# A change to a kernel

A Trainium2 kernel in raw Bass. Each change is traced through the code before it is run; then its result is given, and at the end why.

## The inputs

From the reference program:

~~~python
D_MODEL = 2048
BATCH = 1
SEQ = 256
DEPTH = 1
CTX_LEN = 256
GRID_W = 64
HEAD_DIM = 128
ATT_W = (3 * D_MODEL) // 4
N_Q_HEADS = ATT_W // HEAD_DIM
N_KV_HEADS = 4
Q_PER_KV = N_Q_HEADS // N_KV_HEADS
KV_W = N_KV_HEADS * HEAD_DIM
FNET_W = D_MODEL // 4
N_FNET_GROUPS = 4
FNET_GROUP = FNET_W // N_FNET_GROUPS
ROPE_THETA = 10000.0
ROPE_AXIS_DIM = HEAD_DIM // 2
ROPE_NFREQ = ROPE_AXIS_DIM // 2
Q_BLOCK = 128
EPS = 1e-6
OFF_Q = 0
OFF_K = OFF_Q + ATT_W
OFF_V = OFF_K + KV_W
OFF_ZA = OFF_V + KV_W
OFF_UB = OFF_ZA + ATT_W
OFF_ZB = OFF_UB + FNET_W
OFF_GA = OFF_ZB + FNET_W
OFF_GB = OFF_GA + D_MODEL
IN_W = OFF_GB + D_MODEL
R_ZA = 0
R_UB = OFF_UB - OFF_ZA
R_ZB = OFF_ZB - OFF_ZA
R_GA = OFF_GA - OFF_ZA
R_GB = OFF_GB - OFF_ZA
DEPTH_2 = 2
N_MIXERS = 2
N_SSD_LAYERS = (DEPTH_2 + 1) // 2
N_DSA_LAYERS = DEPTH_2 // 2
DN_ALPHA = (2.0 * DEPTH_2) ** 0.25
DN_BETA = (8.0 * DEPTH_2) ** -0.25
LN_EPS = 1e-5
RMS_EPS = 1e-6
SSD_EXPAND = 2
SSD_D_INNER = SSD_EXPAND * D_MODEL
def setup_inputs(seed=0):
    out = dict(first_inputs(seed))
    for name, value in second_inputs(seed + 1).items():
        if name != "x":
            out[name + "_2"] = value
    return out
def setup_inputs(seed=0):
    import zlib
    import numpy as np
    out = dict(_drawn_inputs(seed))
    spreads = {}
    factors = {'ctx': 3.193,
     'b_ada': 7.295,
     'norm_g': 8.0,
     'q_norm_g': 8.0,
     'k_norm_g': 8.0,
     'final_g': 4.876,
     'ssd_conv_b_2': 5.303,
     'ssd_d_skip_2': 25.742,
     'ssd_norm_g_2': 7.802,
     'dsa_q_norm_g_2': 8.0,
     'dsa_kv_norm_g_2': 8.0}
    for name, (base, spread) in spreads.items():
        noise = np.random.default_rng([zlib.crc32(name.encode()), seed]).standard_normal(out[name].shape)
        drawn = base * np.exp(spread * noise) if base else spread * noise
        out[name] = __import__('jax').numpy.asarray(drawn.astype(out[name].dtype))
    for name, factor in factors.items():
        out[name] = (out[name] * factor).astype(out[name].dtype)
    return out
~~~

## The kernel

This version passes the check below. Parts that the changes do not touch are left out, as marked.

~~~python
from contextlib import ExitStack
import numpy as np
import concourse.bass as bass
from concourse import mybir
F32 = mybir.dt.float32
F32R = mybir.dt.float32r
ALU = mybir.AluOpType
ACT = mybir.ActivationFunctionType
AX_X = mybir.AxisListType.X
ds = bass.ds
P = 128
L = 256
TT = L // P
D = 2048
KD = D // P
CB = 512
EPS = 1e-6
LN_EPS = 1e-5
ROPE_STEPS = 68
HQ, HKV, DH = 12, 4, 128
ATT_SCALE = DH ** -0.5
COL_Q, COL_K, COL_V, COL_ZA, COL_UB, COL_ZB, COL_GA, COL_GB = 0, 1536, 2048, 2560, 4096, 4608, 5120, 7168
# ... lines 23 to 33 left out
T_UNSEEN = T_NEG + 128
T_SEL = T_UNSEEN + 128
# ... lines 36 to 39 left out
T_W = T_DFTC + 256
T_TX = T_ROPE
V_BADA = 0
V_NORM = 48
# ... lines 44 to 49 left out
V_W = 374
RAW = 4
SPLIT = 4
HI2 = 4096
LO = 8192
LO2 = 12288
SPARE = 14336
ZS = LO
# ... lines 58 to 63 stand in the diff
    t[:, T_ID:T_ID + 128] = np.eye(P)
    tri = (i[:, None] <= i[None, :]).astype(np.float32)
    t[:, T_TRI:T_TRI + 384] = np.concatenate([tri, np.ones((P, P)), tri], 1)
    t[:, T_NEG:T_NEG + 128] = np.where(i[None, :] > i[:, None], NEG, 0.0)
    t[:, T_UNSEEN:T_UNSEEN + 128] = np.where(i[None, :] > i[:, None], UNSEEN, 0.0)
    for r in range(4):
        t[r, T_SEL + r % 2] = 1.0
# ... lines 71 to 76 left out
        for tt in range(TT):
# ... lines 78 to 88 left out
        t[:, o + 256:o + 512] = np.sin(th[k * P:(k + 1) * P])
    th = 2 * np.pi * ((i[:, None] * i[None, :]) % P) / P
    ortho = (L * P) ** -0.5
# ... lines 92 to 105 stand in the diff
    blocks("out", 4, 4)
    blocks("ssd_x", 8, 4)
    blocks("ssd_bc", 4, 4)
    blocks("ssd_z", 1, 4)
    blocks("ssd_zo", 7, 8)
    blocks("ssd_out", 4, 1)
    blocks("lat_q", 1, 4)
    blocks("lat_kv", 1, 4, 1, 336)
    blocks("lat_gate0", 2, 4)
    blocks("idx_q", 2, 1)
    blocks("lat_gate", 6, 4)
    for b in range(8):
        tiles.append(("head_q", b, 0, 1, CB))
        tiles.append(("head_kv", b, 0, 4, CB))
    blocks("lat_out", 4, 8)
# ... lines 121 to 138 stand in the diff
        if isinstance(i, int):
            return f(n + step * i)
        return f(n) + i * (f(n + step) - f(n))
    def width(unit):
        return TILES[unit // 2][4]
    BLOCKS = []
    for seg, _, _, _, _ in TILES:
        if seg == "ssd_zo" and all(seg != s for s, _ in BLOCKS):
# ... lines 147 to 153 stand in the diff
                    seg == "in" and b in (1, 5, 6, 7, 8, 9))
                BLOCKS.append((seg, "act" if scalar else "dve"))
    BI = {}
    for n, (seg, _) in enumerate(BLOCKS):
        BI.setdefault(seg, n)
    Z_FREED = sum(1 for seg, who in BLOCKS[:BI["ssd_z"]] if who == "act")
    OUT_FREED = sum(1 for seg, who in BLOCKS[:BI["ssd_z"]] if who == "dve")
# ... lines 161 to 164 left out
    def freed_count(engine, n):
        return sum(1 for _, who in BLOCKS[:n + 1] if who == engine)
    def freed(seg, b=0):
        n = BI[seg]
        if isinstance(b, int):
# ... lines 170 to 177 stand in the diff
        def sem(name):
            return ctx.enter_context(nc.semaphore(name))
        base = (nc.sbuf_base + 31) // 32 * 32
        at = base
        raw = nc.alloc_sbuf_tensor_at("raw", [P, RAW, 4, CB], F32, offset=at)
        at += RAW * 4 * CB * 4
        w_hi = nc.alloc_sbuf_tensor_at("w_hi", [P, SPLIT, 2, CB], F32R, offset=at)
        at += SPLIT * 2 * CB * 4
        w_lo = nc.alloc_sbuf_tensor_at("w_lo", [P, SPLIT, 2, CB], F32R, offset=at)
        at += SPLIT * 2 * CB * 4
        act = nc.alloc_sbuf_tensor_at("act", [P, 2, KD, L], F32R, offset=at)
        actf = nc.alloc_sbuf_tensor_at("actf", [P, 2 * KD * L], F32, offset=at)
        at += 2 * KD * L * 4
        gated = nc.alloc_sbuf_tensor_at("gated", [P, 2, 32, L], F32R, offset=at)
        gatedf = nc.alloc_sbuf_tensor_at("gatedf", [P, 2 * 32 * L], F32, offset=at)
# ... lines 193 to 196 left out
        side = nc.alloc_sbuf_tensor_at("side", [P, 4096], F32, offset=at)
        at += 4096 * 4
        tables = nc.alloc_sbuf_tensor_at("tables", [P, T_W], F32, offset=at)
        at += (T_W * 4 + 31) // 32 * 32
        vec = nc.alloc_sbuf_tensor_at("vec", [P, V_W], F32, offset=at)
# ... lines 202 to 206 left out
        mod = nc.alloc_sbuf_tensor_at("mod", [P, 4, KD], F32, offset=at)
        at += 64 * 4
        sm = nc.alloc_sbuf_tensor_at("sm", [P, 96], F32, offset=at)
        at += 96 * 4
        arena = ctx.enter_context(nc.sbuf_tensor("arena", [P, (at - nc.sbuf_base) // 4], F32))
        ident = tables[:, T_ID:T_ID + 128]
        tx = tables[:, T_TX:T_TX + 1792]
        dtf = gatedf[:, EX:EX + 1792]
        ps = ctx.enter_context(nc.psum_tensor("ps", [P, 8, 512], F32))
        raw_landed = [sem(f"raw_landed{s}") for s in range(RAW)]
# ... lines 217 to 228 stand in the diff
                cols = [COL_K, COL_V, COL_Q, COL_Q + 512, COL_Q + 1024,
                        COL_ZA, COL_ZA + 512, COL_ZA + 1024, COL_ZB, COL_UB]
                return [(0, 4, rows(a["w_in"], k0, cols[b]))]
            if seg in ("gate_a", "gate_b") and j % 3 == 2:
                k0 = 1024 * (seg == "gate_b") + 512 * (j // 3)
                return [(0, 4, rows(a["w_ada"], k0, b * CB + 2 * D))]
            if seg in ("gate_a", "gate_b"):
# ... lines 236 to 270 left out
        def each(engine, turns, body):
            body(0)
            if turns > 1:
                with engine.Fori(1, turns) as i:
                    body(i)
        def last_apart(engine, seg, turns, body):
            after = max(n for n, t in enumerate(TILES) if t[0] == seg) + 1
# ... lines 278 to 297 left out
        S = {n: sem(n) for n in names}
        block = ctx.enter_context(nc.Block())
        @block.sync
# ... lines 301 to 308 stand in the diff
                n0 = FIRST[seg]
                def two(i):
                    for k in range(2):
# ... lines 312 to 319 stand in the diff
            segment("proj", 4, 4)
            segment("out", 4, 4)
            segment("ssd_x", 4, 8)
            segment("ssd_bc", 4, 4)
            for n in range(FIRST["ssd_z"], FIRST["ssd_zo"]):
# ... lines 325 to 331 stand in the diff
                n0 = FIRST["ssd_zo"]
                for j in range(4):
                    load(n0 + j, i, i, 8)
                for t in range(4):
                    out_tile(n0 + 4 + t, i, t, i, 8)
            each(sp, 7, scan_loads)
# ... lines 338 to 349 left out
        def _(e):
            def split(u, i=0, step=0):
                t, h = u // 2, u % 2
                w = width(u)
                if h == 0:
                    e.wait_ge(raw_landed[t % RAW], linear(landed, t, step // 2, i))
                if nth(u) >= SPLIT:
                    e.wait_ge(units_used, linear(lambda v: nth(v) - SPLIT + 1, u, step, i))
                e.activation(w_hi[:, nth(u) % SPLIT, :, :w], raw[:, t % RAW, 2 * h:2 * h + 2, :w],
# ... lines 359 to 365 stand in the diff
            def segment(seg, per, nblocks, epilogue):
                u0 = 2 * FIRST[seg]
                def two(i):
                    for k in range(2):
                        splits(u0 + (k * per * 2) + 4, 2 * per, i, 4 * per)
                        epilogue(2 * i + k, k)
                last_apart(e, seg, nblocks // 2, two)
            def root(out_, in_, ready, value, done):
                e.wait_ge(ready, value)
                e.activation(out_, in_, ACT.Sqrt).then_inc(done, 1)
            vr = side
            n = 0
            def small(dst, src):
                e.dma_start(dst, src).then_inc(S["small_loaded"], 16)
# ... lines 380 to 393 left out
            def rows_in(dst, src):
                e.dma_start(dst, src).then_inc(S["rows_in"], 16)
# ... lines 396 to 399 left out
            rows_in(tables[:, P:T_W], a["tables"][:, P:T_W])
            cols = gated[:, 1, 16:24, :].rearrange("p a b -> p (a b)").rearrange("p (k m) -> p k m", m=P)
            e.wait_ge(S["vec_ready"], 1)
            e.wait_ge(S["c_zero"], 1)
            e.activation(sm[:, 0:32], vec[:, V_C:V_C + 32], ACT.Silu).then_inc(S["silu_c"], 1)
            e.wait_ge(S["silu_c"], 1)
            e.activation(cols[:, :, 0:2], sm[:, 0:32].rearrange("p (j k) -> p k j", j=2),
# ... lines 407 to 443 stand in the diff
                    for tt in range(4 if b == 0 else 2):
                        bank = tt if b == 0 else (0 if b % 2 == 0 else 2) + tt
                        if nrope >= 2:
                            e.wait_ge(S["ss_ready"], nrope - 1)
                        e.activation(side[:, (nrope % 2) * 512:(nrope % 2) * 512 + 512], ps[:, bank, :],
                                     ACT.Square).then_inc(S["sq_ready"], 1)
# ... lines 450 to 453 left out
                elif b == 1:
                    for tt in range(4):
                        e.activation(gatedf[:, LO2 + 2048 + tt * 512:LO2 + 2560 + tt * 512], ps[:, 4 + tt, :],
                                     ACT.Copy).then_inc(act_freed if tt == 3 else S["half_read"], 1)
# ... lines 458 to 461 left out
            for kv in range(HKV):
                e.wait_ge(S["k_turned"], kv + 1)
                e.activation(side[:, kv * 512:(kv + 1) * 512], ps[:, 4 + kv, :], ACT.Copy).then_inc(S["kt_ready"], 1)
# ... lines 465 to 467 left out
            def kv_turn(kv):
# ... lines 469 to 480 left out
                def turn(j):
                    e.wait_ge(S["probs_turned"], 3 * kv + j + 1)
                    e.activation(pt.rearrange("p (b c) -> p b c", b=2), ps[:, 6:8, :], ACT.Copy).then_inc(S["pt_ready"], 1)
                def high(j):
                    e.wait_ge(S["o_gated"], 3 * kv + j + 1)
                    fixed()
                    e.activation(gated[:, 0, ds(3 * kv + j, 1), :],
                                 t0[:, (j % 2) * 256:(j % 2) * 256 + 256].unsqueeze(1), ACT.Copy).then_inc(S["o_hi"], 1)
                e.wait_ge(S["qt_turned"], kv + 1)
                e.activation(qt[:, 0:512], ps[:, 3, :], ACT.Copy).then_inc(S["qt_ready"], 1)
                e.activation(qt[:, 512:768], ps[:, 2, 0:256], ACT.Copy).then_inc(S["qt_ready"], 1)
# ... lines 492 to 506 left out
                e.wait_ge(units_used, ready("in", 6) + 8 * kv)
                for n in range(2):
                    done = act_freed if n == 1 else S["half_read"]
                    if isinstance(kv, int) and kv == 3:
                        e.activation(gatedf[:, HI2 + 3072 + n * 512:HI2 + 3584 + n * 512], ps[:, n, :],
                                     ACT.Copy).then_inc(done, 1)
# ... lines 513 to 609 left out
            def differences(g, lo, n):
# ... lines 611 to 614 left out
                for m in range(lo, lo + n):
# ... lines 616 to 618 left out
                    ins = e.activation(ex[:, o:o + w], rb[:, h * 256 + tt * 128:h * 256 + 256], ACT.Relu,
                                       scale=-1.0, bias=sm[:, 76 + tt * 8 + h:77 + tt * 8 + h])
                    if m % 8 == 7:
                        ins.then_inc(S["diff_ready"], 1)
            def decay(g, n):
                e.wait_ge(S["diff_ready"], 2 * g + n + 1)
                part = ex[:, n * 1536:(n + 1) * 1536]
# ... lines 626 to 636 left out
            def y_scale(g):
                e.wait_ge(S["y_step"], 4 * g + 4)
                for n in range(2):
                    part = tx[:, n * 512:(n + 1) * 512]
                    e.activation(part, part, ACT.Copy, scale=sm[:, 44 + n:45 + n]).then_inc(S["y_ready"], 1)
            def y_high(g, o=0):
                e.wait_ge(S["g_staged"], g + 1)
                for c in range(4):
                    if c % 2 == 0:
                        e.wait_ge(S["y_turned"], 2 * g + 1 + c // 2)
                    e.activation(gated[:, 0, o + c, :], ps[:, 6 + c // 2, (c % 2) * 256:(c % 2) * 256 + 256], ACT.Copy,
                                 scale=sm[:, 72 + c:73 + c]).then_inc(S["y_hi"], 1)
# ... lines 649 to 796 left out
            def heads_turn(t, k, ahead, i, softmax=True, project=True):
# ... lines 798 to 806 left out
                def turn(h):
                    if softmax:
                        e.wait_ge(S["hs_turned"], 4 * (t - 1) + h + 1)
                        e.activation(actf[:, 6912 + (h % 2) * 384:7296 + (h % 2) * 384], ps[:, 6, 0:384],
                                     ACT.Copy).then_inc(S["hs_pt"], 1)
                def high(h):
                    if softmax:
# ... lines 814 to 817 left out
                        e.activation(gated[:, 0, ds(n, 1), :], actf[:, o:o + 256].unsqueeze(1),
                                     ACT.Copy).then_inc(S["ho_hi"], 1)
                def read(part, bank, name):
                    if project:
                        w = actf[:, k * 3072 + part * 1024:k * 3072 + (part + 1) * 1024]
                        e.wait_ge(units_used, nth(2 * FIRST["head_q"]) + 2 + part + 4 * t)
                        e.activation(w.rearrange("p (b c) -> p b c", b=2), ps[:, bank:bank + 2, :],
                                     ACT.Copy, scale=1.0 if part else ATT_SCALE).then_inc(S[name], 1)
# ... lines 826 to 864 left out
        def _(e):
            def split(u, i=0, step=0):
                t, h = u // 2, u % 2
                w, slot = width(u), nth(u) % SPLIT
                e.wait_ge(hi_done, linear(lambda v: nth(v) + 1, u, step, i))
                e.tensor_tensor(w_lo[:, slot, :, :w], raw[:, t % RAW, 2 * h:2 * h + 2, :w],
                                w_hi[:, slot, :, :w].bitcast(F32), ALU.subtract).then_inc(lo_done, 1)
            def gate_sum(u, i, step):
                t, h = u // 2, u % 2
                seg, b, j, _, _ = TILES[t]
                row = 8 * (seg == "gate_b") + 4 * (j // 3) + 2 * h
# ... lines 876 to 896 stand in the diff
                def two(i):
                    for k in range(2):
                        splits(u0 + (k * per * 2) + 4, 2 * per, i, 4 * per)
                        epilogue(2 * i + k, k)
                last_apart(e, seg, nblocks // 2, two)
            def mean_root_rstd(n, ss_sem, ss_value, size, mean, root, done, eps=EPS):
                e.wait_ge(ss_sem, ss_value)
                e.tensor_scalar(sm[:, 36:36 + n], sm[:, 32:32 + n], 1.0 / size, eps, ALU.mult, ALU.add).then_inc(mean, 1)
                e.wait_ge(root, 1)
                e.reciprocal(sm[:, 44:44 + n], sm[:, 40:40 + n]).then_inc(done, 1)
            cols = gated[:, 1, 16:24, :].rearrange("p a b -> p (a b)").rearrange("p (k m) -> p k m", m=P)
# ... lines 908 to 910 left out
            e.memset(cols.bitcast(F32), 0.0).then_inc(S["c_zero"], 1)
            e.wait_ge(S["vec_turned"], 1)
            e.tensor_copy(vec[:, :], ps[:, 4, 0:V_W]).then_inc(S["vec_ready"], 1)
            e.wait_ge(S["silu_c"], 1)
            e.wait_ge(S["c_hi"], 1)
# ... lines 916 to 943 stand in the diff
                    o = SPARE + v * 1024 + c * 256
                    t = (HI2 if v else LO) + (4 * q + c) * 256
# ... lines 946 to 959 stand in the diff
                steps += 1
                ins.then_inc(S["rope_step"], 1)
            def settle():
# ... lines 963 to 969 stand in the diff
                        bank = tt if b == 0 else (0 if b % 2 == 0 else 2) + tt
                        src = ps[:, bank, :].rearrange("p (h d) -> p h d", d=DH)
                        if b == 0:
                            dst = gatedf[:, LO2 + tt * 512:LO2 + (tt + 1) * 512]
                        else:
                            dst = gatedf[:, HI2 + tt * 1536 + (b - 2) * 512:HI2 + tt * 1536 + (b - 1) * 512]
                        heads = dst.rearrange("p (h d) -> p h d", d=DH)
# ... lines 977 to 982 left out
                        e.tensor_scalar(sm[:, 48:52], sm[:, 32:36], 1.0 / DH, EPS, ALU.mult, ALU.add).then_inc(S["ss_ready"], 1)
# ... lines 984 to 987 left out
                        if tt == (3 if b == 0 else 1):
                            ins.then_inc(dve_freed, 1)
                            e.wait_ge(dve_freed, freed("in", b))
# ... lines 991 to 1013 left out
            def kv_turn(kv):
# ... lines 1015 to 1025 left out
                def norm(j):
# ... lines 1027 to 1031 left out
                    e.tensor_tensor(v, v, sm[:, 62:64].unsqueeze(2).to_broadcast([P, 2, 512]), ALU.mult).then_inc(S["probs_ready"], 1)
# ... lines 1033 to 1127 left out
            def conv(nb, ch0):
                def go(b, k):
# ... lines 1130 to 1132 left out
                    for s in range(4):
                        for fc in range(4):
                            ch = 4 * b + ch0 + fc
                            o = (fc % 2) * 256
                            src = ps[:, 2 * k + fc // 2, o:o + 256]
# ... lines 1138 to 1256 left out
            def scan_turn(g, i):
                def ahead(m, n=1):
                    splits(ZO + m, n, i, 16)
                def add(t):
# ... lines 1261 to 1353 left out
            for c in range(6):
                bank, o = (4 + c // 2, (c % 2) * 256) if c < 4 else (6, (c - 4) * 256)
                gain = V_QN + c if c < 4 else V_KVN + c - 4
                dst = tx[:, c * 256:(c + 1) * 256] if c < 4 else t0[:, (c - 4) * 256:(c - 3) * 256]
# ... lines 1358 to 1485 left out
            add = residual("lat_out", "half_read")
# ... lines 1487 to 1492 left out
        def _(e):
            def fixed():
                e.wait_ge(S["small_loaded"], 16 * 13)
            def bc(dst, src, done):
                e.dma_start(dst, src.partition_broadcast(P)).then_inc(done, 16)
# ... lines 1498 to 1509 left out
            e.wait_ge(act_freed, freed("in", 1))
# ... lines 1511 to 1515 left out
            e.wait_ge(dve_freed, freed("out", 3))
# ... lines 1517 to 1529 left out
            def stage_scan(g):
# ... lines 1531 to 1542 left out
                e.tensor_copy(sm[:, 72:76], vec[:, ds(4 * g + V_SSDG, 4)]).then_inc(S["g_staged"], 1)
# ... lines 1544 to 1548 left out
            e.wait_ge(units_used, nth(2 * FIRST["lat_out"]))
            bc(side[:, 0:D], a["ln_g_2"][1, :], S["fin_rows"])
            bc(side[:, D:2 * D], a["ln_b_2"][1, :], S["fin_rows"])
# ... lines 1552 to 1554 left out
                e.dma_start(o_v[:, :, q * 512:(q + 1) * 512], x[:, :, q * 512:(q + 1) * 512]).then_inc(S["stored"], 16)
            e.wait_ge(S["stored"], 64)
# ... lines 1557 to 1563 stand in the diff
            def tokens_out(banks, left, kc, slot, c, first, last, w=CB):
                for bank, (hi, lo) in zip(banks, left):
                    e.matmul(ps[:, bank, :w], hi, w_hi[:, slot, c, :w], start=first, stop=False)
                    e.matmul(ps[:, bank, :w], hi, w_lo[:, slot, c, :w], start=False, stop=False)
                    ins = e.matmul(ps[:, bank, :w], lo, w_hi[:, slot, c, :w], start=False, stop=last)
                return ins
            def features_out(bank, hi, lo, slot, c, first, last):
# ... lines 1571 to 1578 left out
            def tok(src, kc, tt):
                return src[:, 0, kc, tt * P:(tt + 1) * P], src[:, 1, kc, tt * P:(tt + 1) * P]
            def gemm(u0, n, src, bank, by_token, i=0, step=0, w=CB, kc0=0, starts=True, ends=True, after=None):
                for m in range(n):
                    def body(c, slot, m=m):
                        kc = kc0 + 2 * m + c
                        if after is not None and kc % 4 == 0:
                            e.wait_ge(after, kc // 4 + 1)
                        first, last = starts and m == 0 and c == 0, ends and m == n - 1 and c == 1
                        if by_token:
                            return tokens_out((bank, bank + 1), (tok(src, kc, 0), tok(src, kc, 1)), kc, slot, c, first, last, w)
                        return features_out(bank, src[:, 0, kc, :], src[:, 1, kc, :], slot, c, first, last)
                    unit(u0 + m, i, step, body)
            def pair_free(n, i=0):
                for sem_, who in ((act_freed, "act"), (dve_freed, "dve")):
                    if n >= 2 and isinstance(i, int) and freed_count(who, n + 2 * i - 2):
                        e.wait_ge(sem_, freed_count(who, n + 2 * i - 2))
            def segment(seg, per, nblocks, body):
                n0 = BI[seg]
                who = BLOCKS[n0][1]
                mine = act_freed if who == "act" else dve_freed
                other, its = (dve_freed, "dve") if who == "act" else (act_freed, "act")
                pair_free(n0)
                def two(i):
                    for k in range(2):
                        done = freed_count(who, n0 - 1) - 1 + k
                        if done >= 0:
                            e.wait_ge(mine, done + 2 * i)
                        if k == 1 and freed_count(its, n0 - 1):
                            e.wait_ge(other, freed_count(its, n0 - 1))
                        body(2 * i + k, k, i, 2 * FIRST[seg] + 2 * per * k, 4 * per)
                each(e, nblocks // 2, two)
            def turn4(src_at, q, b):
                for c in range(4):
                    for tt in range(2):
                        ins = e.transpose(ps[:, b + c // 2, (c % 2) * 256 + tt * P:(c % 2) * 256 + (tt + 1) * P],
                                          src_at(4 * q + c, tt), ident)
                return ins
            e.wait_ge(S["small_loaded"], 16 * 13)
            o = 0
            for n, rows in enumerate((102, 96, 96, 80)):
                ins = e.transpose(ps[:, 4, o:o + rows], t0[0:rows, n * P:(n + 1) * P], ident[0:rows, 0:rows])
# ... lines 1621 to 1676 stand in the diff
                    continue
                if b < 4:
                    e.wait_ge(dve_freed, freed("in", 0))
                else:
                    pair_free(BI["in"] + b)
                gemm(u0, 8, act, 2 * (b % 2), b < 5)
            e.wait_ge(S["rope_step"], ROPE_STEPS)
            e.wait_ge(act_freed, freed("in", 1))
# ... lines 1685 to 1687 left out
                    ins = e.transpose(ps[:, 4 + kv, tt * P:(tt + 1) * P], gatedf[:, o:o + P], ident)
                ins.then_inc(S["k_turned"], 1)
# ... lines 1690 to 1696 stand in the diff
                def product(m):
                    if isinstance(kv, int):
# ... lines 1699 to 1730 left out
                if isinstance(kv, int) and kv == 0:
                    e.wait_ge(act_freed, freed("in", 5))
# ... lines 1733 to 1740 left out
                e.wait_ge(act_freed, freed("in", 5) + kv)
# ... lines 1742 to 1760 left out
            e.wait_ge(act_freed, freed("in", 9))
# ... lines 1762 to 1831 left out
            def x_block(b, k, i, u0, step):
                first = k == 0 and isinstance(i, int)
                after = S["x2_lo"] if first else None
# ... lines 1835 to 1888 left out
            def out_tile(t, g, u0, i, step, high=0, low=YL):
                n = 4 * g + t
                e.wait_ge(dve_freed, out_freed(n - 2))
                bank = 2 * (t % 2)
                for m in range(2):
                    def body(c, slot, m=m):
                        kc = 2 * m + c
                        left = [(gated[:, 0, high + kc, tt * P:(tt + 1) * P],
                                 gated[:, 1, low + kc, tt * P:(tt + 1) * P]) for tt in range(2)]
                        return tokens_out((bank, bank + 1), left, kc, slot, c, kc == 0, kc == 3)
# ... lines 1899 to 1954 left out
            for h in range(16):
# ... lines 1956 to 1959 left out
                bank = 4 + h % 4
# ... lines 1961 to 2069 left out
~~~

## The check

Each version is built for the chip and then run in the instruction-level simulator with its race detector on. The run must end, and the outputs must be finite and agree with the reference within bounds. A version can fail by a data race, a semaphore race, a deadlock, NaN or inf, wrong values, a read of memory that it has not written, or a refusal by the build. The simulator fills memory that was never written with NaN and refuses most reads of bytes that still belong to an earlier tile.

## Change 1, to the kernel above

~~~diff
--- before.py
+++ after.py
@@ -58,6 +58,7 @@
 EX = LO + 2048
 RB = LO + 5120
 YL = 28
+ROWS = 7168
 def make_tables():
     t = np.zeros((P, T_W), np.float32)
     i = np.arange(P)
@@ -92,14 +93,22 @@
     t[:, T_DFTC:T_DFTC + 128] = np.cos(th) * ortho
     t[:, T_DFTC + 128:T_DFTC + 256] = -np.sin(th) * ortho
     return t
+ADA_ORDER = (0, 4, 1, 5, 2, 6, 3, 7)
+ADA_KEYS = ((), (), (), (), (0,), (1,), (), (2, 3))
 def tile_list():
     tiles = []
     def blocks(seg, n, per, dmas=1, width=CB):
         for b in range(n):
             for j in range(per):
                 tiles.append((seg, b, j, dmas, width))
-    blocks("ada", 8, 4)
-    blocks("in", 10, 4)
+    for b, after in zip(ADA_ORDER, ADA_KEYS):
+        for j in range(4):
+            tiles.append(("ada", b, j, 1, CB))
+        for j in after:
+            tiles.append(("key", 0, j, 1, CB))
+    for b in range(1, 10):
+        for j in range(4):
+            tiles.append(("in", b, j, 1, CB))
     blocks("gate_a", 4, 6)
     blocks("gate_b", 4, 6)
     blocks("proj", 4, 4)
@@ -121,18 +130,23 @@
     return tiles
 def by_vector(tile):
     return tile[0] in ("gate_a", "gate_b") and tile[2] % 3 == 2
+def unsplit(tile):
+    return tile[0] == "ada" and tile[2] == 3
 def build(nc, a, out, acs_dram):
     TILES = tile_list()
     NU = 2 * len(TILES)
     FIRST = {}
     for n, t in enumerate(TILES):
         FIRST.setdefault(t[0], n)
-    SPLITS = [0]
+    SPLITS, LOWS = [0], [0]
     for t in TILES:
-        SPLITS += [SPLITS[-1] + (not by_vector(t))] * 1
-        SPLITS += [SPLITS[-1] + (not by_vector(t))] * 1
+        for _ in range(2):
+            SPLITS.append(SPLITS[-1] + (not by_vector(t) and not unsplit(t)))
+            LOWS.append(LOWS[-1] + (not unsplit(t)))
     def nth(u):
         return SPLITS[u]
+    def lows(u):
+        return LOWS[u]
     def landed(tile):
         return 16 * sum(TILES[t][3] for t in range(tile % RAW, tile + 1, RAW))
     def linear(f, n, step, i):
@@ -147,7 +161,7 @@
             for _ in range(7):
                 BLOCKS.append((seg, "act"))
                 BLOCKS.extend([(seg, "dve")] * 4)
-        elif seg not in ("head_q", "head_kv") and all(seg != s for s, _ in BLOCKS):
+        elif seg not in ("head_q", "head_kv", "key") and all(seg != s for s, _ in BLOCKS):
             nb = 1 + max(t[1] for t in TILES if t[0] == seg)
             for b in range(nb):
                 scalar = seg in ("gate_a", "gate_b", "ssd_z", "lat_q", "lat_kv", "lat_gate0", "idx_q", "lat_gate") or (
@@ -170,8 +184,9 @@
             return freed_count(BLOCKS[n + b][1], n + b)
         return freed_count(BLOCKS[n][1], n) + b
     def ready(seg, b=0):
-        per = 2 * sum(t[:2] == (seg, 0) and not by_vector(t) for t in TILES)
-        return nth(2 * FIRST[seg]) + per + per * b
+        b0 = TILES[FIRST[seg]][1]
+        per = 2 * sum(t[:2] == (seg, b0) and not by_vector(t) for t in TILES)
+        return nth(2 * FIRST[seg]) + per + per * (b - b0)
     with ExitStack() as ctx:
         def sb(name, shape, dt=F32):
             return ctx.enter_context(nc.sbuf_tensor(name, shape, dt))
@@ -217,12 +232,15 @@
         hi_done = sem("hi_done")
         lo_done = sem("lo_done")
         units_used = sem("units_used")
+        unsplit_used = sem("unsplit_used")
         act_freed = sem("act_freed")
         dve_freed = sem("dve_freed")
         def tile_source(seg, b, j):
             def rows(w, k0, c0, n=CB, chunks=4):
                 return w[k0:k0 + chunks * P, :].rearrange("(c p) n -> p c n", p=P)[:, :, ds(c0, n)]
             k0 = j * 512
+            if seg == "key":
+                return [(0, 4, rows(a["w_in"], k0, COL_K))]
             if seg == "ada":
                 return [(0, 4, rows(a["w_ada"], k0, b * CB))]
             if seg == "in":
@@ -301,8 +319,10 @@
         def _(sp):
             def load(n, b, i=0, step=0):
                 seg, _, j, _, w = TILES[n]
-                if n >= RAW or not isinstance(i, int):
-                    sp.wait_ge(lo_done, 2 * (n - RAW) + 2 + 2 * step * i)
+                if n >= RAW and unsplit(TILES[n - RAW]):
+                    sp.wait_ge(unsplit_used, sum(unsplit(t) for t in TILES[:n - RAW + 1]))
+                elif n >= RAW or not isinstance(i, int):
+                    sp.wait_ge(lo_done, lows(2 * (n - RAW) + 2) + 2 * step * i)
                 for c0, c, src in tile_source(seg, b, j):
                     sp.dma_start(raw[:, n % RAW, c0:c0 + c, :w], src).then_inc(raw_landed[n % RAW], 16)
             def segment(seg, per, nblocks):
@@ -312,8 +332,7 @@
                         for j in range(per):
                             load(n0 + k * per + j, 2 * i + k, i, 2 * per)
                 each(sp, nblocks // 2, two)
-            segment("ada", 4, 8)
-            for n in range(FIRST["in"], FIRST["gate_a"]):
+            for n in range(FIRST["gate_a"]):
                 load(n, TILES[n][1])
             segment("gate_a", 6, 4)
             segment("gate_b", 6, 4)
@@ -325,7 +344,7 @@
                 load(n, 0)
             def out_tile(n, g, t, i, step):
                 w = a["ssd_w_out_2"].rearrange("(g c p) n -> p g c n", p=P, c=4)
-                sp.wait_ge(lo_done, 2 * (n - RAW) + 2 + 2 * step * i)
+                sp.wait_ge(lo_done, lows(2 * (n - RAW) + 2) + 2 * step * i)
                 sp.dma_start(raw[:, n % RAW:n % RAW + 1, :, :],
                              w[:, ds(g, 1), :, t * CB:(t + 1) * CB]).then_inc(raw_landed[n % RAW], 16)
             def scan_loads(i):
@@ -359,7 +378,7 @@
                              ACT.Copy).then_inc(hi_done, 1)
             def splits(u0, n, i=0, step=0):
                 for u in range(u0, u0 + n):
-                    if u < NU and not by_vector(TILES[u // 2]):
+                    if u < NU and not by_vector(TILES[u // 2]) and not unsplit(TILES[u // 2]):
                         split(u, i, step)
             def fixed():
                 e.wait_ge(S["small_loaded"], 16 * 13)
@@ -407,37 +426,79 @@
                          ACT.Copy).then_inc(S["c_hi"], 1)
             splits(0, 4)
             e.wait_ge(S["rows_in"], 16 * 5)
-            for n in range(4):
-                splits(4 + 4 * n, 4)
-                src = x[:, n, :] if n < 2 else side[:, (n - 2) * D:(n - 1) * D]
-                e.activation(gatedf[:, n * D:(n + 1) * D], src, ACT.Square,
+            def rows_of(n):
+                return x[:, n, :] if n < 2 else side[:, (n - 2) * D:(n - 1) * D]
+            def square(n):
+                e.activation(gatedf[:, n * D:(n + 1) * D], rows_of(n), ACT.Square,
                              accum_out=sm[:, 32 + n:33 + n]).then_inc(S["squares1"], 1)
-            root(sm[:, 40:44], sm[:, 36:40], S["mean1"], 1, S["root1"])
-            splits(20, 2)
-            e.wait_ge(S["rstd1"], 1)
-            e.wait_ge(S["squares1"], 4)
-            for n in range(4):
-                src = x[:, n, :] if n < 2 else side[:, (n - 2) * D:(n - 1) * D]
-                dst = gatedf[:, n * D:(n + 1) * D] if n < 2 else src
-                e.activation(dst, src, ACT.Copy, scale=sm[:, 44 + n:45 + n]).then_inc(S["xn_ready"], 1)
-                splits(22 + 4 * n, 4 if n < 3 else 2)
-            for n in range(8):
-                splits(36 + 4 * n, 4)
+            def normalise(n):
+                e.activation(gatedf[:, n * D:(n + 1) * D] if n < 2 else rows_of(n), rows_of(n), ACT.Copy,
+                             scale=sm[:, 44 + n:45 + n]).then_inc(S["xn_ready"], 1)
+            def h_copy(n):
                 o = (LO if n < 4 else HI2) + (n % 4) * 1024
-                b = 4 + 2 * (n % 2)
+                b = 2 * (n % 2)
                 e.wait_ge(S["h_turned"], n + 1)
                 e.activation(gatedf[:, o:o + 1024].rearrange("p (b c) -> p b c", b=2), ps[:, b:b + 2, :],
                              ACT.Copy).then_inc(S["h_copied"], 1)
-            for n in range(8):
+            def h_high(n):
                 r, q = (gated if n % 2 else act), n // 2
                 o = SPARE + (n % 2) * 1024
                 e.wait_ge(S["h_affine"], 4 * n + 4)
                 e.activation(r[:, 0, 4 * q:4 * q + 4, :], gatedf[:, o:o + 1024].rearrange("p (c t) -> p c t", c=4),
                              ACT.Copy).then_inc(S["h_hi"], 1)
-            u0 = 2 * FIRST["in"]
+            splits(4, 2)
+            square(0)
+            splits(6, 4)
+            square(1)
+            splits(10, 2)
+            square(2)
+            splits(12, 2)
+            square(3)
+            splits(14, 4)
+            root(sm[:, 40:44], sm[:, 36:40], S["mean1"], 1, S["root1"])
+            splits(18, 2)
+            e.wait_ge(S["rstd1"], 1)
+            e.wait_ge(S["squares1"], 4)
+            normalise(0)
+            splits(20, 2)
+            normalise(1)
+            splits(22, 4)
+            normalise(2)
+            splits(26, 2)
+            normalise(3)
+            splits(28, 2)
+            h_copy(0)
+            for n in range(3):
+                splits(32 + n, 1)
+                h_copy(1 + n)
+            splits(35, 2)
+            h_copy(4)
+            splits(37, 1)
+            h_copy(5)
+            splits(40, 1)
+            h_copy(6)
+            splits(41, 1)
+            h_copy(7)
+            splits(42, 1)
+            h_high(0)
+            splits(43, 1)
+            h_high(1)
+            splits(44, 3)
+            h_high(2)
+            splits(47, 1)
+            h_high(3)
+            splits(48, 13)
+            h_high(4)
+            splits(61, 1)
+            h_high(5)
+            splits(62, 10)
+            h_high(6)
+            h_high(7)
+            splits(72, 2)
+            u0 = 2 * FIRST["in"] - 8
             nrope = 0
             for b in range(6):
-                early = 2 if b in (3, 4, 5) else 0
+                early = (6, 0, 0, 2, 2, 2)[b]
                 splits(u0 + 8 * b + 4 + early, 8 - early)
                 e.wait_ge(units_used, ready("in", b))
                 if b in (0, 2, 3, 4):
@@ -876,21 +937,21 @@
                 acc = side[:, ds(D + 512 * (b + 2 * i), 512)]
                 if h == 0:
                     e.wait_ge(raw_landed[t % RAW], linear(landed, t, step // 2, i))
-                e.wait_ge(lo_done, linear(lambda v: v, u, step, i))
+                e.wait_ge(lo_done, linear(lows, u, step, i))
                 if row == 0:
                     ins = e.tensor_scalar(acc, raw[:, t % RAW, 2 * h, :], sm[:, 0:1], None, ALU.mult)
                 else:
                     ins = e.scalar_tensor_tensor(out=acc, in0=raw[:, t % RAW, 2 * h, :], scalar=sm[:, row:row + 1],
                                                  in1=acc, op0=ALU.mult, op1=ALU.add)
                 ins.then_inc(S["gate_step"], 1)
-                e.wait_ge(S["gate_step"], linear(lambda v: v - nth(v) + 1, u, step, i))
+                e.wait_ge(S["gate_step"], linear(lambda v: lows(v) - nth(v) + 1, u, step, i))
                 e.scalar_tensor_tensor(out=acc, in0=raw[:, t % RAW, 2 * h + 1, :], scalar=sm[:, row + 1:row + 2],
                                        in1=acc, op0=ALU.mult, op1=ALU.add).then_inc(lo_done, 1)
             def splits(u0, n, i=0, step=0):
                 for u in range(u0, u0 + n):
                     if u < NU and by_vector(TILES[u // 2]):
                         gate_sum(u, i, step)
-                    elif u < NU:
+                    elif u < NU and not unsplit(TILES[u // 2]):
                         split(u, i, step)
             def segment(seg, per, nblocks, epilogue):
                 u0 = 2 * FIRST[seg]
@@ -916,28 +977,27 @@
             e.tensor_tensor(cols[:, :, 2:4], sm[:, 0:32].rearrange("p (j k) -> p k j", j=2),
                             cols[:, :, 0:2].bitcast(F32), ALU.subtract).then_inc(S["c_ready"], 1)
             splits(0, 4)
-            def ada_rows(b):
-                e.wait_ge(units_used, ready("ada", b))
-                e.tensor_scalar(actf[0:4, 512 * b:512 * b + 512], ps[0:4, 2 * (b % 2), :], 1.0, None,
+            def ada_rows(p):
+                e.wait_ge(unsplit_used, p + 1)
+                o = ROWS + 512 * (p % 2)
+                e.tensor_scalar(actf[0:4, o:o + 512], ps[0:4, 4 + p % 2, :], 1.0, None,
                                 ALU.mult).then_inc(dve_freed, 1)
-            for b in range(8):
-                splits(8 * b + 4, 8)
-                if b == 1:
-                    mean_root_rstd(4, S["squares1"], 4, D, S["mean1"], S["root1"], S["rstd1"])
-                ada_rows(b)
-            e.wait_ge(S["mod_turned"], 1)
-            for v in range(2):
-                sh = ps[:, 1, v:32:2]
-                sc = ps[:, 1, 32 + v:64:2]
-                e.tensor_tensor(mod[:, 2 * v + 1, :], sh, vec[:, V_BADA:V_BADA + 16], ALU.add).then_inc(S["mod_step"], 1)
-                e.tensor_tensor(mod[:, 2 * v, :], sc, vec[:, V_BADA + 16:V_BADA + 32], ALU.add).then_inc(S["mod_step"], 1)
-                e.wait_ge(S["mod_step"], 2 * v + 2)
-                e.scalar_tensor_tensor(out=mod[:, 2 * v, :], in0=mod[:, 2 * v, :], scalar=1.0,
-                                       in1=vec[:, V_NORM:V_NORM + 16], op0=ALU.add, op1=ALU.mult).then_inc(S["mod_ready"], 1)
-            e.wait_ge(S["mod_ready"], 2)
-            e.wait_ge(S["h_copied"], 8)
+            def modulate(q):
+                e.wait_ge(S["mod_turned"], q + 1)
+                part = mod[:, :, 4 * q:4 * q + 4]
+                def turned(o):
+                    return ps[:, 7, o + 8 * q:o + 8 * q + 8].rearrange("p (c v) -> p v c", v=2)
+                def vector(o):
+                    return vec[:, o + 4 * q:o + 4 * q + 4].unsqueeze(1).to_broadcast([P, 2, 4])
+                e.tensor_tensor(part[:, 1:4:2, :], turned(0), vector(V_BADA), ALU.add).then_inc(S["mod_step"], 1)
+                e.tensor_tensor(part[:, 0:4:2, :], turned(32), vector(V_BADA + 16), ALU.add).then_inc(S["mod_step"], 1)
+                e.wait_ge(S["mod_step"], 2 * q + 2)
+                e.scalar_tensor_tensor(out=part[:, 0:4:2, :], in0=part[:, 0:4:2, :], scalar=1.0,
+                                       in1=vector(V_NORM), op0=ALU.add, op1=ALU.mult).then_inc(S["mod_ready"], 1)
             def affine(n):
                 v, q = n % 2, n // 2
+                e.wait_ge(S["mod_ready"], q + 1)
+                e.wait_ge(S["h_copied"], 8)
                 if n >= 2:
                     e.wait_ge(S["h_lo"], n - 1)
                 for c in range(4):
@@ -946,14 +1006,58 @@
                     e.tensor_scalar(gatedf[:, o:o + 256], gatedf[:, t:t + 256],
                                     mod[:, 2 * v, 4 * q + c:4 * q + c + 1], mod[:, 2 * v + 1, 4 * q + c:4 * q + c + 1],
                                     ALU.mult, ALU.add).then_inc(S["h_affine"], 1)
-            affine(0)
-            for n in range(8):
-                if n < 7:
-                    affine(n + 1)
+            def h_low(n):
                 e.wait_ge(S["h_hi"], n + 1)
                 o = SPARE + (n % 2) * 1024
                 low(gatedf[:, o:o + 1024], gated if n % 2 else act, 4 * (n // 2), 4).then_inc(S["h_lo"], 1)
-            u0 = 2 * FIRST["in"]
+            splits(4, 8)
+            ada_rows(0)
+            splits(12, 6)
+            mean_root_rstd(4, S["squares1"], 4, D, S["mean1"], S["root1"], S["rstd1"])
+            splits(18, 2)
+            ada_rows(1)
+            splits(20, 4)
+            splits(24, 2)
+            modulate(0)
+            splits(26, 2)
+            ada_rows(2)
+            splits(28, 8)
+            ada_rows(3)
+            splits(36, 5)
+            modulate(1)
+            splits(41, 1)
+            affine(0)
+            affine(1)
+            splits(42, 2)
+            h_low(0)
+            h_low(1)
+            ada_rows(4)
+            splits(44, 2)
+            affine(2)
+            affine(3)
+            splits(46, 2)
+            h_low(2)
+            h_low(3)
+            splits(48, 6)
+            ada_rows(5)
+            splits(54, 4)
+            modulate(2)
+            affine(4)
+            affine(5)
+            splits(58, 4)
+            h_low(4)
+            h_low(5)
+            splits(62, 2)
+            ada_rows(6)
+            splits(64, 8)
+            ada_rows(7)
+            modulate(3)
+            affine(6)
+            affine(7)
+            h_low(6)
+            h_low(7)
+            splits(72, 2)
+            u0 = 2 * FIRST["in"] - 8
             steps = 0
             def step(ins):
                 nonlocal steps
@@ -963,7 +1067,7 @@
                 e.wait_ge(S["rope_step"], steps)
             nrope = 0
             for b in range(6):
-                early = 2 if b in (3, 4, 5) else 0
+                early = (6, 0, 0, 2, 2, 2)[b]
                 splits(u0 + 8 * b + 4 + early, 8 - early)
                 if b in (0, 2, 3, 4):
                     for tt in range(4 if b == 0 else 2):
@@ -1557,7 +1661,7 @@
         @block.tensor
         def _(e):
             def unit(u, i, step, body):
-                e.wait_ge(lo_done, linear(lambda v: v + 1, u, step, i))
+                e.wait_ge(lo_done, linear(lambda v: lows(v) + 1, u, step, i))
                 for c in range(2):
                     last = body(c, nth(u) % SPLIT)
                 last.then_inc(units_used, 1)
@@ -1621,56 +1725,110 @@
                 o += rows
             ins.then_inc(S["vec_turned"], 1)
             cols = gated[:, 1, 16:24, :].rearrange("p a b -> p (a b)").rearrange("p (k m) -> p k m", m=P)
-            def modulation(b, k, i, u0, step, bank=0, m0=0, n=8):
+            def modulation(p, m0, n):
                 for m in range(m0, m0 + n):
                     def body(c, slot, m=m):
                         kc = 2 * m + c
-                        e.matmul(ps[:, bank + 2 * k, :], cols[:, kc, :], w_hi[:, slot, c, :], start=kc == 0, stop=False)
-                        return e.matmul(ps[:, bank + 2 * k, :], cols[:, kc, :], w_lo[:, slot, c, :], start=False, stop=kc == 15)
-                    unit(u0 + m - m0, i, step, body)
+                        e.matmul(ps[:, 4 + p % 2, :], cols[:, kc, :], w_hi[:, slot, c, :], start=kc == 0, stop=False)
+                        return e.matmul(ps[:, 4 + p % 2, :], cols[:, kc, :], w_lo[:, slot, c, :], start=False, stop=False)
+                    unit(2 * ADA[p] + m, 0, 0, body)
+            def modulation_rest(p):
+                t = ADA[p] + 3
+                e.wait_ge(raw_landed[t % RAW], landed(t))
+                for c in range(4):
+                    ins = e.matmul(ps[:, 4 + p % 2, :], cols[:, 12 + c, :].bitcast(F32), raw[:, t % RAW, c, :],
+                                   start=False, stop=c == 3)
+                ins.then_inc(unsplit_used, 1)
+            def turn_rows(p):
+                e.wait_ge(dve_freed, p + 1)
+                for c in range(4):
+                    o = ROWS + 512 * (p % 2) + c * P
+                    w = 8 * ADA_ORDER[p] + 2 * c
+                    ins = e.matmul(ps[:, 7, w:w + 2], actf[0:4, o:o + P],
+                                   tables[0:4, T_SEL:T_SEL + 2], start=True, stop=True)
+                if p % 2 == 1:
+                    ins.then_inc(S["mod_turned"], 1)
+            def turn_xn(n):
+                src = gatedf if n < 4 else side
+                e.wait_ge(S["xn_ready"], 2 if n < 4 else 4)
+                e.wait_ge(S["rows_in"], 16 * 5)
+                if n >= 2:
+                    e.wait_ge(S["h_copied"], n - 1)
+                turn4(lambda c, tt: src[:, tt * D + c * P:tt * D + (c + 1) * P], n % 4,
+                      2 * (n % 2)).then_inc(S["h_turned"], 1)
+            def keys(j, between=None):
+                e.wait_ge(S["h_lo"], 2 * j + 2)
+                for m in range(2):
+                    def body(c, slot, m=m):
+                        kc = 4 * j + 2 * m + c
+                        ins = tokens_out([0, 1, 2, 3],
+                                         [tok(act, kc, 0), tok(act, kc, 1), tok(gated, kc, 0), tok(gated, kc, 1)],
+                                         kc, slot, c, kc == 0, kc == 15)
+                        if between and m == 0 and c == 0:
+                            between()
+                        return ins
+                    unit(2 * KEY[j] + m, 0, 0, body)
             e.wait_ge(S["c_ready"], 1)
-            ADA = BI["ada"]
-            assert ADA == 0
-            def first_two(i):
-                for k in range(2):
-                    if k == 1:
-                        e.wait_ge(dve_freed, 2 * i)
-                    modulation(2 * i + k, k, i, 8 * k, 16)
-                    if k == 1:
-                        e.wait_ge(dve_freed, 2 * i + 1)
-            each(e, 2, first_two)
-            def turn_rows(b0, b1):
-                e.wait_ge(dve_freed, freed("ada", b1 - 1))
-                for c in range(4 * b0, 4 * b1):
-                    ins = e.matmul(ps[:, 1, 2 * c:2 * c + 2], actf[0:4, c * P:(c + 1) * P],
-                                   tables[0:4, T_SEL:T_SEL + 2], start=True, stop=True)
-                return ins
-            for b in range(4, 8):
-                e.wait_ge(dve_freed, b - 1)
-                for half in range(2):
-                    modulation(b, b % 2, 0, 8 * b + 4 * half, 0, m0=4 * half, n=4)
-                    n = 2 * (b - 4) + half
-                    src = gatedf if n < 4 else side
-                    if n == 0:
-                        e.wait_ge(S["xn_ready"], 4)
-                        e.wait_ge(S["rows_in"], 16 * 5)
-                    if n >= 2:
-                        e.wait_ge(S["h_copied"], n - 1)
-                    turn4(lambda c, tt: src[:, tt * D + c * P:tt * D + (c + 1) * P], n % 4,
-                          4 + 2 * (n % 2)).then_inc(S["h_turned"], 1)
-                turn_rows(0 if b == 4 else b - 1, b)
-            e.wait_ge(S["h_copied"], 8)
-            turn_rows(7, 8).then_inc(S["mod_turned"], 1)
-            e.wait_ge(S["mod_ready"], 2)
-            for b in range(6):
-                u0 = 2 * FIRST["in"] + 8 * b
-                if b < 2:
+            ADA = [n for n, t in enumerate(TILES) if t[0] == "ada" and t[2] == 0]
+            KEY = [n for n, t in enumerate(TILES) if t[0] == "key"]
+            assert BI["ada"] == 0 and ADA[4] == 16 and KEY[0] == 20
+            modulation(0, 0, 6)
+            modulation_rest(0)
+            modulation(1, 0, 2)
+            turn_rows(0)
+            modulation(1, 2, 4)
+            modulation_rest(1)
+            e.wait_ge(dve_freed, 1)
+            modulation(2, 0, 2)
+            turn_rows(1)
+            modulation(2, 2, 4)
+            modulation_rest(2)
+            e.wait_ge(dve_freed, 2)
+            modulation(3, 0, 2)
+            turn_rows(2)
+            turn_xn(0)
+            for n in range(3):
+                modulation(3, 2 + n, 1)
+                turn_xn(1 + n)
+            modulation(3, 5, 1)
+            modulation_rest(3)
+            e.wait_ge(dve_freed, 3)
+            modulation(4, 0, 1)
+            turn_xn(4)
+            modulation(4, 1, 1)
+            turn_rows(3)
+            turn_xn(5)
+            for n in range(2):
+                modulation(4, 2 + n, 1)
+                turn_xn(6 + n)
+            modulation(4, 4, 2)
+            modulation_rest(4)
+            keys(0)
+            e.wait_ge(dve_freed, 4)
+            modulation(5, 0, 2)
+            turn_rows(4)
+            modulation(5, 2, 4)
+            modulation_rest(5)
+            keys(1)
+            e.wait_ge(dve_freed, 5)
+            modulation(6, 0, 2)
+            turn_rows(5)
+            modulation(6, 2, 4)
+            modulation_rest(6)
+            e.wait_ge(dve_freed, 6)
+            modulation(7, 0, 2)
+            turn_rows(6)
+            modulation(7, 2, 4)
+            modulation_rest(7)
+            keys(2, lambda: turn_rows(7))
+            keys(3)
+            for b in range(1, 6):
+                u0 = 2 * FIRST["in"] - 8 + 8 * b
+                if b == 1:
                     for m in range(8):
-                        if b == 0 and m % 2 == 0:
-                            e.wait_ge(S["h_lo"], m + 2)
-                        def body(c, slot, m=m, b=b):
+                        def body(c, slot, m=m):
                             kc = 2 * m + c
-                            return tokens_out([4 * b + t for t in range(4)],
+                            return tokens_out([4, 5, 6, 7],
                                               [tok(act, kc, 0), tok(act, kc, 1), tok(gated, kc, 0), tok(gated, kc, 1)],
                                               kc, slot, c, kc == 0, kc == 15)
                         unit(u0 + m, 0, 0, body)
@@ -1690,7 +1848,7 @@
             probs = gatedf[:, LO2:LO2 + 1024]
             pt = gatedf[:, LO2 + 1024:LO2 + 2048]
             qt = side[:, 3328:4096]
-            u0 = 2 * FIRST["in"] + 48
+            u0 = 2 * FIRST["in"] + 40
             pair_free(BI["in"] + 6)
             def kv_turn(kv):
                 token = isinstance(kv, int) and kv == 3
~~~

### Trace

1. Hunks in order.
- Constant `ROWS = 7168`, an offset into `actf`.
- `tile_list`: ada blocks reordered, `key` tiles interleaved, `in` starting at b=1.
- `unsplit`, `LOWS`, `lows`; `BLOCKS` skips `key`; `ready` rebased on `b0`.
- New semaphore `unsplit_used`; a `key` tile source.
- Sync engine: slot waits on `unsplit_used` or `lows`.
- Scalar engine: a hand-written schedule of squares, normalise, `h_copy` (banks 0-3) and `h_high`.
- Vector engine: `ada_rows` (banks 4/5 to `actf`), `modulate` (bank 7), `affine`, `h_low`.
- Tensor engine: `modulation`, `modulation_rest` on raw F32, `turn_rows`, `turn_xn`, `keys`; `in` offsets moved by 8.

2. Tile numbers. Blocks p0..p4 take tiles 0-19, key0 is 20, p5 21-24, key1 25, p6 26-29, p7 30-33, key2 34, key3 35, and `in` b=1 starts at 36. That is 36+36=72 tiles, so `gate_a` stays at 72 and `t % RAW` is unchanged after it. The asserts `ADA[4] == 16 and KEY[0] == 20` hold. Unsplit tiles are 3, 7, 11, 15, 19, 24, 29, 33; sixteen units fewer are split, a multiple of `SPLIT`, so later slots keep their phase.

3. Counters. Values of `nth`: p0 0-5, p1 6-11, p2 12-17, p3 18-23, p4 24-29, key0 30-31, p5 32-37, key1 38-39, p6 40-45, p7 46-51, key2 52-53, key3 54-55, `in` b=1 from 56 (unit 72). The tensor queue uses units in this same order, so `units_used` matches. `ready("in", 0)` = 56+8-8 = 56, the count after key3; `ready("in", 6)` = 56+48. `lows(v) - nth(v)` counts vector units only, as `v - nth(v)` did. `BLOCKS` keeps 8 ada and 10 `in` entries, so `freed("in", 0)` is still 9.

4. Can a raw slot be overwritten early? Tile 7 waits for `unsplit_used` 1, tile 28 (slot 0, after tile 24) for 6, tile 37 for 8. These are incremented by the last matmul of `modulation_rest`, the only reader. Other tiles wait for `lows(2 * (n - RAW) + 2)`, which covers both halves; the low split follows the high split through `hi_done`. Closed.

5. Does `modulation_rest` compute the right term? j=3 gives rows from 1536, chunks 12-15, matching `cols[:, 12 + c, :]`. Units m=0..5 give chunks 0-11 with `start` only at kc 0. Columns 0:2 and 2:4 of `cols` hold high and low parts; each multiplies the full F32 weight, and T_SEL adds the rows. Operands are both F32 in SBUF, output one bank. Right.

6. `turn_rows(0)` reads `T_SEL`, loaded by `rows_in`, while the tensor queue's own `rows_in` wait comes only in `turn_xn`. Is the read ordered? It waits `dve_freed` 1 from `ada_rows(0)`, which follows `splits(4, 8)` on the vector queue; those wait for `hi_done` of units 4-11, which the scalar queue issues after `e.wait_ge(S["rows_in"], 16 * 5)`. So the chain closes it.

7. Bank 7: the PSUM page of the Trainium skill says two engines on one bank and quadrant collide even at different columns. `modulate(0)` reads after `mod_turned` 1 (`turn_rows(1)`). The next writer, `turn_rows(2)`, waits `dve_freed` 3, and `ada_rows(2)` stands after `modulate(0)`, whose reads were awaited through `mod_step`. Likewise `turn_rows(4)` waits 5, after `modulate(1)`, and `turn_rows(6)` waits 7, after `modulate(2)`. `in` b=1 writes bank 7 only after keys(3) saw `h_lo` 8, behind `mod_ready` 4. No overlap.

8. Banks 4/5: modulation p waits `dve_freed` p-1 for p>=2, the reader of the same bank. First use of bank 4 follows `c_ready`, behind the `vec` copy. Banks 0-3: `turn_xn(n)` waits `h_copied` n-1, and keys(0) needs `h_lo` 2, which needs `h_copied` 8. Closed.

9. SBUF reuse. `ROWS` 7168..8192 is `act[:, 1, 12:16]`. `ada_rows(p)` rewrites the half read by `turn_rows(p-2)`; `modulation_rest(p)` is queued after it, and the skill's TensorE page has matmuls complete in program order. `h_low(6)` fills the area, after `modulate(3)` has waited for `turn_rows(7)`. `cols` at 12288..14336 is outside `h_low`'s 8192..12288; the b=0 copies into LO2 follow `units_used` 56, after all modulation. `h_low(2q+1)` overwrites `LO + 1024*q`, the source of `affine(2q)`, already done. `affine(n)` waits `h_lo` n-1 before refilling SPARE.

10. Deadlock, first part. Scalar unit u needs `units_used` >= nth-3. Units 12,13 need 8: p1 m=0,1, before `turn_rows(0)`. Units 16,17 need 10, past `turn_rows(0)`, whose `ada_rows(0)` needs lows only through unit 11. The `root1` wait needs `mean1`, after vector units 16,17, already split high. Unit 25 needs 16, past `turn_rows(1)`; `ada_rows(1)` needs units through 19. `modulate(0)` then finds `mod_turned` 1.

11. Middle. `h_copy(0)` needs `turn_rows(2)`, i.e. `ada_rows(2)` after unit 27: high done. Unit 36 needs 25, unit 32 used, lows ready. `h_copy(5)` needs `turn_rows(3)` and vector units through 35, all issued. Unit 42 needs 29, unit 36 used; vector `splits(36, 5)` does not ask for 41. `h_high(0)` needs `affine(0)`, after unit 41's high part and `h_copied` 8, both earlier. Unit 44 needs 31, key0 m=0, so `h_lo` 2: `h_low(0)`, `h_low(1)` follow units 42,43 and `h_high(0)`, `h_high(1)`, all before unit 44.

12. Last part. Unit 54 needs 39, key1, so `h_lo` 4, after unit 47 and `h_high(3)`: earlier. Unit 60 needs 43, past `turn_rows(5)`; `ada_rows(5)` needs units through 53. Units 68-71 need 49-52, past `turn_rows(6)`, whose `ada_rows(6)` needs units through 63. `modulate(3)` needs `turn_rows(7)` inside key2, which needs `h_lo` 6 and unit 68's low part, both queued earlier. `h_high(6)` follows, then units 72,73 need 53,54 (key2), and 74,75 need 55,56 (key3, `h_lo` 8). Every wait points backward; the loaded tiles behind them were checked in step 4.

13. `modulate` values: block q sits at columns 8q, block 4+q at 32+8q, as `w = 8 * ADA_ORDER[p] + 2 * c` writes. The `(c v) -> v c` view feeds `mod` rows 1,3 (shift) and 0,2 (scale), with biases at 4q. Each instruction has at most one PSUM tensor input. `affine` waits `mod_ready` q+1.

14. Unit continuity: `u0` = 64; b=0 with early 6 splits 74,75, then b=1 starts at 76. Tensor b=1 starts at 72, and kv at 72+40=112. No gap or repeat.

15. Forecast: no fault found. The riskiest new access is `turn_rows(0)` reading `T_SEL`, closed by the scalar queue's `rows_in` wait ahead of `splits(4, 2)`; next is bank 7, closed by the order of `modulate` before the next `ada_rows`. Left-out lines using the old unit counts remain a small risk. The version is expected to pass.

Verdict before the run: it passes the check (chance of passing: 85 in 100).

### Result

The version passed the check. It also gave the right result on a Trainium2 chip.

## Why change 1 passed

A near version deadlocked:

~~~text
DeadlockException: Deadlock detected!
simulate(): machine quiescent with 47 timeline(s) still parked — deadlock:
  core 0 I-1552: parked on SemWait { wait: SyncWait { sync_type: semaphore, id: 102, ant_name: Some("raw_landed2"), wait_mode: sem_ge_imm, wait_value: Some(320), wait_reg: None }, receive_overhead_ns: 4 }
  core 0 I-221: parked on SemWait { wait: SyncWait { sync_type: semaphore, id: 105, ant_name: Some("lo_done"), wait_mode: sem_ge_imm, wait_value: Some(134), wait_reg: None }, receive_overhead_ns: 0 }
[cut]
~~~

From that version to this one:

~~~diff
--- before.py
+++ after.py
@@ -945,5 +945,5 @@
                                                  in1=acc, op0=ALU.mult, op1=ALU.add)
                 ins.then_inc(S["gate_step"], 1)
-                e.wait_ge(S["gate_step"], linear(lambda v: v - nth(v) + 1, u, step, i))
+                e.wait_ge(S["gate_step"], linear(lambda v: lows(v) - nth(v) + 1, u, step, i))
                 e.scalar_tensor_tensor(out=acc, in0=raw[:, t % RAW, 2 * h + 1, :], scalar=sm[:, row + 1:row + 2],
                                        in1=acc, op0=ALU.mult, op1=ALU.add).then_inc(lo_done, 1)
~~~

The change could most easily have broken far from its new schedule, in the gate segments, whose waits were once computed from the raw unit number. Sixteen units (eight `unsplit` tiles) now increment neither `hi_done` nor `lo_done`. Before the change, `v - nth(v)` counted the earlier `by_vector` units; with `nth` skipping unsplit units too, it counts sixteen more.

The first `by_vector` tile is 74, so its first unit is 148. There `nth(148)` = 132 and `lows(148)` = 132. The passing line `lows(v) - nth(v) + 1` waits for `gate_step` 1, which the instruction just issued supplies. The near version's `v - nth(v) + 1` waits for 17. Only that one increment has been issued, and the later ones stand behind the wait on the same queue.

The message fits. `lo_done` can reach only 132. The wait for 134 is `lows(150)`, which `load` needs before it refills tile 74's slot with tile 78. `raw_landed2` at 320 is `landed(78)`: twenty tiles of slot 2, sixteen each. Assigning I-221 to that load, and I-1552 to a reader of tile 78, is likely, since the message names no engine.

The deciding rule comes from the code: a wait's value must count only increments already reachable.

The trace in hindsight. The forecast was right. Step 3 decided the point that the near run exposes: "`lows(v) - nth(v)` counts vector units only", though it gave no gate unit; at unit 148 the wait is 132 - 132 + 1 = 1. Steps 10 to 12 closed the new schedule, and their thresholds recount correctly, such as unit 44 needing `units_used` 31 and unit 60 needing 43. Step 15 kept a doubt about left-out lines using old unit counts; the pass settles that for the simulator, and the separate chip run gave the right result. No step rested on a guess.

To carry over. When a change makes some units skip a semaphore's increments, recompute every wait derived from unit numbers, including those in later segments that the new schedule never touches, at the first unit that uses them.
